# Reordering of the attention and GDN pre-processing block: delayed probability-value matmuls on PE, earlier softmax scaling on DVE, moved SiLU calls and fill order

A Trainium2 kernel in raw Bass, reviewed for correctness before it was run.

## The reference

~~~python
import math
import jax, jax.numpy as jnp
from jax import lax
import numpy as np
D_MODEL = 1024
BATCH = 1
SEQ = 256
DEPTH = 2
GRID_W = 64
ROPE_THETA = 10000.0
NORM_EPS = 1e-6
Q_BLOCK = 128
GDN_HEADS = 4
GDN_DK = 128
GDN_DV = 128
GDN_CONV = 5
GDN_CHUNK = 64
DIFF_HEADS = 4
DIFF_DQK = 64
DIFF_DV = 2 * DIFF_DQK
GQA_HEADS = 8
GQA_KV = 2
GQA_DH = 64
N_BRANCH = 3
GDN_W = GDN_HEADS * GDN_DV
DIFF_W = DIFF_HEADS * DIFF_DV
GQA_W = GQA_HEADS * GQA_DH
GDN_QKV = GDN_HEADS * (2 * GDN_DK + GDN_DV)
IN_SIZES = (
    GDN_QKV,
    GDN_W,
    2 * GDN_HEADS,
    2 * GDN_HEADS,
    DIFF_HEADS * 2 * DIFF_DQK,
    DIFF_HEADS * 2 * DIFF_DQK,
    DIFF_W,
    GQA_HEADS * GQA_DH,
    GQA_KV * GQA_DH,
    GQA_KV * GQA_DH,
    N_BRANCH * D_MODEL,
)
IN_COLS = sum(IN_SIZES)
N_GROUPS = 4
EXPERTS_PER_GROUP = 8
N_EXPERTS = N_GROUPS * EXPERTS_PER_GROUP
TOPK = 2
EXPERT_FF = 512
MOE_BLOCK = 256
kernel_name = 'hybrid_gdn_diff_axialgqa_hiermoe_encoder'
def _rmsnorm(x, w):
    xf = x.astype(jnp.float32)
    y = xf * lax.rsqrt(jnp.mean(xf * xf, axis=-1, keepdims=True) + NORM_EPS)
    return (y * w.astype(jnp.float32)).astype(x.dtype)
def _l2norm(x):
    return x * lax.rsqrt(jnp.sum(x * x, axis=-1, keepdims=True) + NORM_EPS)
def _split_cols(p):
    idx = []
    acc = 0
    for s in IN_SIZES[:-1]:
        acc += s
        idx.append(acc)
    return jnp.split(p, idx, axis=-1)
def _rope_tables(pos, dim):
    inv = 1.0 / (ROPE_THETA ** (jnp.arange(0, dim, 2, dtype=jnp.float32) / dim))
    ang = pos.astype(jnp.float32)[:, None] * inv[None, :]
    ang = jnp.concatenate([ang, ang], axis=-1)
    return (jnp.cos(ang), jnp.sin(ang))
def _apply_rope(x, cos, sin):
    c = cos[:, None, :].astype(x.dtype)
    s = sin[:, None, :].astype(x.dtype)
    half = x.shape[-1] // 2
    rot = jnp.concatenate([-x[..., half:], x[..., :half]], axis=-1)
    return x * c + rot * s
def _axial_rope(x, cos_r, sin_r, cos_c, sin_c):
    half = x.shape[-1] // 2
    return jnp.concatenate([_apply_rope(x[..., :half], cos_r, sin_r),
                            _apply_rope(x[..., half:], cos_c, sin_c)], axis=-1)
def _to_qblocks(x):
    b, s = x.shape[:2]
    x = x.reshape((b, s // Q_BLOCK, Q_BLOCK) + x.shape[2:])
    return jnp.moveaxis(x, 1, 0)
def _from_qblocks(y):
    nb, b, qb = y.shape[:3]
    return jnp.moveaxis(y, 0, 1).reshape((b, nb * qb) + y.shape[3:])
def _short_conv(x, w):
    c = x.shape[-1]
    pad = GDN_CONV // 2
    return lax.conv_general_dilated(x, w[:, None, :].astype(x.dtype), window_strides=(1,),
                                    padding=[(pad, pad)], dimension_numbers=('NWC', 'WIO', 'NWC'),
                                    feature_group_count=c)
def _gated_delta_chunked(q, k, v, beta, g):
    bsz, nh, s, dk = q.shape
    dv = v.shape[-1]
    c = GDN_CHUNK
    n = s // c
    q = q.reshape(bsz, nh, n, c, dk) * (dk ** -0.5)
    k = k.reshape(bsz, nh, n, c, dk)
    v = v.reshape(bsz, nh, n, c, dv)
    beta = beta.reshape(bsz, nh, n, c)
    gc = jnp.cumsum(g.reshape(bsz, nh, n, c), axis=-1)
    idx = jnp.arange(c)
    incl = idx[:, None] >= idx[None, :]
    strict = idx[:, None] > idx[None, :]
    decay = jnp.exp(jnp.where(incl, gc[..., :, None] - gc[..., None, :], -jnp.inf))
    kb = k * beta[..., None]
    lmat = jnp.where(strict, jnp.einsum('bhnid,bhnjd->bhnij', kb, k) * decay, 0.0)
    tmat = lmat + jnp.eye(c, dtype=jnp.float32)
    rhs = jnp.concatenate([v * beta[..., None], kb * jnp.exp(gc)[..., None]], axis=-1)
    sol = lax.linalg.triangular_solve(tmat, rhs, left_side=True, lower=True, unit_diagonal=True)
    u, w = sol[..., :dv], sol[..., dv:]
    intra = jnp.einsum('bhnid,bhnjd->bhnij', q, k) * decay
    q_dec = q * jnp.exp(gc)[..., None]
    k_dec = k * jnp.exp(gc[..., -1:] - gc)[..., None]
    g_last = jnp.exp(gc[..., -1])
    xs = (jnp.moveaxis(u, 2, 0), jnp.moveaxis(w, 2, 0), jnp.moveaxis(intra, 2, 0),
          jnp.moveaxis(q_dec, 2, 0), jnp.moveaxis(k_dec, 2, 0), jnp.moveaxis(g_last, 2, 0))
    def step(state, inp):
        u_n, w_n, intra_n, qd_n, kd_n, gl_n = inp
        v_new = u_n - jnp.einsum('bhck,bhkv->bhcv', w_n, state)
        o_n = jnp.einsum('bhck,bhkv->bhcv', qd_n, state) + jnp.einsum('bhij,bhjv->bhiv', intra_n, v_new)
        state = state * gl_n[..., None, None] + jnp.einsum('bhck,bhcv->bhkv', kd_n, v_new)
        return state, o_n
    s0 = jnp.zeros((bsz, nh, dk, dv), jnp.float32)
    _, o = lax.scan(step, s0, xs)
    return jnp.moveaxis(o, 0, 2).reshape(bsz, nh, s, dv)
def _gdn_mixer(qkv, z, b_raw, a_raw, conv_w, a_log, dt_bias, norm_w):
    bsz, s, _ = qkv.shape
    qkv = jax.nn.silu(_short_conv(qkv, conv_w))
    q, k, v = jnp.split(qkv, [GDN_HEADS * GDN_DK, 2 * GDN_HEADS * GDN_DK], axis=-1)
    def heads(t, d):
        return jnp.transpose(t.reshape(bsz, s, GDN_HEADS, d).astype(jnp.float32), (0, 2, 1, 3))
    q = _l2norm(heads(q, GDN_DK))
    k = _l2norm(heads(k, GDN_DK))
    v = heads(v, GDN_DV)
    beta = jax.nn.sigmoid(b_raw.astype(jnp.float32)).reshape(bsz, s, 2, GDN_HEADS)
    g = -jnp.exp(a_log.astype(jnp.float32)) * jax.nn.softplus(
        a_raw.astype(jnp.float32).reshape(bsz, s, 2, GDN_HEADS) + dt_bias.astype(jnp.float32))
    beta = jnp.transpose(beta, (2, 0, 3, 1))
    g = jnp.transpose(g, (2, 0, 3, 1))
    o_fwd = _gated_delta_chunked(q, k, v, beta[0], g[0])
    fl = lambda t: jnp.flip(t, axis=2)
    o_bwd = fl(_gated_delta_chunked(fl(q), fl(k), fl(v), fl(beta[1]), fl(g[1])))
    o = jnp.transpose(o_fwd + o_bwd, (0, 2, 1, 3))
    o = _rmsnorm(o, norm_w) * jax.nn.silu(z.astype(jnp.float32).reshape(bsz, s, GDN_HEADS, GDN_DV))
    return o.reshape(bsz, s, GDN_W).astype(qkv.dtype)
def _diff_mixer(q, k, v, lam_vecs, norm_w, lambda_init, cos, sin):
    bsz, s, _ = q.shape
    q = _apply_rope(q.reshape(bsz, s, 2 * DIFF_HEADS, DIFF_DQK), cos, sin)
    q = q.reshape(bsz, s, DIFF_HEADS, 2, DIFF_DQK) * (DIFF_DQK ** -0.5)
    k = _apply_rope(k.reshape(bsz, s, 2 * DIFF_HEADS, DIFF_DQK), cos, sin)
    k = k.reshape(bsz, s, DIFF_HEADS, 2, DIFF_DQK)
    v = v.reshape(bsz, s, DIFF_HEADS, DIFF_DV)
    lv = lam_vecs.astype(jnp.float32)
    lam = jnp.exp(jnp.sum(lv[0] * lv[1])) - jnp.exp(jnp.sum(lv[2] * lv[3])) + lambda_init
    def block(qb):
        sc = jnp.einsum('bqhmd,bshmd->bhmqs', qb, k).astype(jnp.float32)
        p = jax.nn.softmax(sc, axis=-1)
        pd = (p[:, :, 0] - lam * p[:, :, 1]).astype(v.dtype)
        return jnp.einsum('bhqs,bshe->bqhe', pd, v)
    o = _from_qblocks(lax.map(block, _to_qblocks(q)))
    o = _rmsnorm(o, norm_w) * (1.0 - lambda_init)
    return o.reshape(bsz, s, DIFF_W)
def _gqa_mixer(q, k, v, qn_w, kn_w, cos_r, sin_r, cos_c, sin_c):
    bsz, s, _ = q.shape
    q = _rmsnorm(q.reshape(bsz, s, GQA_HEADS, GQA_DH), qn_w)
    k = _rmsnorm(k.reshape(bsz, s, GQA_KV, GQA_DH), kn_w)
    v = v.reshape(bsz, s, GQA_KV, GQA_DH)
    q = _axial_rope(q, cos_r, sin_r, cos_c, sin_c) * (GQA_DH ** -0.5)
    k = _axial_rope(k, cos_r, sin_r, cos_c, sin_c)
    q = q.reshape(bsz, s, GQA_KV, GQA_HEADS // GQA_KV, GQA_DH)
    def block(qb):
        sc = jnp.einsum('bqkgd,bskd->bkgqs', qb, k).astype(jnp.float32)
        p = jax.nn.softmax(sc, axis=-1).astype(v.dtype)
        return jnp.einsum('bkgqs,bskd->bqkgd', p, v)
    o = _from_qblocks(lax.map(block, _to_qblocks(q)))
    return o.reshape(bsz, s, GQA_W)
def _hier_moe(h, wg, bg, we, be, w1, w3, w2):
    bsz, s, d = h.shape
    t = bsz * s
    ht = h.reshape(t, d)
    gprob = jax.nn.softmax((ht @ wg).astype(jnp.float32) + bg.astype(jnp.float32), axis=-1)
    gp, gidx = lax.top_k(gprob, 1)
    elog = ((ht @ we).astype(jnp.float32) + be.astype(jnp.float32)).reshape(t, N_GROUPS, EXPERTS_PER_GROUP)
    elog = jnp.take_along_axis(elog, gidx[:, :, None], axis=1)[:, 0]
    ep, eidx = lax.top_k(jax.nn.softmax(elog, axis=-1), TOPK)
    ep = ep / jnp.sum(ep, axis=-1, keepdims=True)
    weights = (gp * ep).astype(h.dtype)
    expert_id = (gidx * EXPERTS_PER_GROUP + eidx).astype(jnp.int32)
    a = t * TOPK
    p_len = ((a + N_EXPERTS * (MOE_BLOCK - 1) + MOE_BLOCK - 1) // MOE_BLOCK) * MOE_BLOCK
    n_blocks = p_len // MOE_BLOCK
    flat_e = expert_id.reshape(-1)
    flat_w = weights.reshape(-1)
    flat_t = jnp.repeat(jnp.arange(t, dtype=jnp.int32), TOPK)
    order = jnp.argsort(flat_e)
    se = flat_e[order]
    counts = jnp.bincount(flat_e, length=N_EXPERTS).astype(jnp.int32)
    start = jnp.cumsum(counts) - counts
    pcounts = ((counts + MOE_BLOCK - 1) // MOE_BLOCK) * MOE_BLOCK
    pend = jnp.cumsum(pcounts)
    pstart = pend - pcounts
    dest = pstart[se] + (jnp.arange(a, dtype=jnp.int32) - start[se])
    tok_buf = jnp.full((p_len,), t, jnp.int32).at[dest].set(flat_t[order])
    w_buf = jnp.zeros((p_len,), h.dtype).at[dest].set(flat_w[order])
    blk_e = jnp.minimum(jnp.searchsorted(pend, jnp.arange(n_blocks, dtype=jnp.int32) * MOE_BLOCK, side='right'),
                        N_EXPERTS - 1)
    x_pad = jnp.concatenate([ht, jnp.zeros((1, d), h.dtype)], axis=0)
    xb = x_pad[tok_buf].reshape(n_blocks, MOE_BLOCK, d)
    def expert_block(args):
        xblk, e = args
        return (jax.nn.silu(xblk @ w1[e]) * (xblk @ w3[e])) @ w2[e]
    yb = lax.map(expert_block, (xb, blk_e)).reshape(p_len, d) * w_buf[:, None]
    out = jnp.zeros((t + 1, d), h.dtype).at[tok_buf].add(yb)[:t]
    return out.reshape(bsz, s, d)
def setup_inputs(seed: int = 0) -> dict:
    key = jax.random.key(seed)
    ks = jax.random.split(key, 32)
    f32 = jnp.float32
    nrm = lambda k, shape, scale: jax.random.normal(k, shape, f32) * scale
    gain = lambda k, shape: 1.0 + 0.02 * jax.random.normal(k, shape, f32)
    lo, hi = math.log(0.001), math.log(0.1)
    dt = jnp.exp(jax.random.uniform(ks[5], (DEPTH, 2, GDN_HEADS), f32) * (hi - lo) + lo)
    return {
        'x': jax.random.normal(ks[0], (BATCH, SEQ, D_MODEL), f32),
        'attn_norm_w': gain(ks[1], (DEPTH, D_MODEL)),
        'w_in': nrm(ks[2], (DEPTH, D_MODEL, IN_COLS), D_MODEL ** -0.5),
        'gdn_conv_w': nrm(ks[3], (DEPTH, GDN_CONV, GDN_QKV), GDN_CONV ** -0.5),
        'gdn_a_log': jnp.log(jax.random.uniform(ks[4], (DEPTH, 2, GDN_HEADS), f32, 1.0, 16.0)),
        'gdn_dt_bias': dt + jnp.log(-jnp.expm1(-dt)),
        'gdn_norm_w': gain(ks[6], (DEPTH, GDN_DV)),
        'diff_lambda': nrm(ks[7], (DEPTH, 4, DIFF_DQK), 0.1),
        'diff_norm_w': gain(ks[8], (DEPTH, DIFF_DV)),
        'gqa_q_norm_w': gain(ks[9], (DEPTH, GQA_DH)),
        'gqa_k_norm_w': gain(ks[10], (DEPTH, GQA_DH)),
        'w_branch_a': nrm(ks[11], (DEPTH, GDN_W, D_MODEL), GDN_W ** -0.5),
        'w_branch_b': nrm(ks[12], (DEPTH, DIFF_W, D_MODEL), DIFF_W ** -0.5),
        'w_branch_c': nrm(ks[13], (DEPTH, GQA_W, D_MODEL), GQA_W ** -0.5),
        'w_out': nrm(ks[14], (DEPTH, D_MODEL, D_MODEL), D_MODEL ** -0.5),
        'ffn_norm_w': gain(ks[15], (DEPTH, D_MODEL)),
        'router_group_w': nrm(ks[16], (DEPTH, D_MODEL, N_GROUPS), D_MODEL ** -0.5),
        'router_group_b': nrm(ks[17], (DEPTH, N_GROUPS), 0.01),
        'router_expert_w': nrm(ks[18], (DEPTH, D_MODEL, N_EXPERTS), D_MODEL ** -0.5),
        'router_expert_b': nrm(ks[19], (DEPTH, N_EXPERTS), 0.01),
        'expert_w_gate': nrm(ks[20], (DEPTH, N_EXPERTS, D_MODEL, EXPERT_FF), D_MODEL ** -0.5),
        'expert_w_up': nrm(ks[21], (DEPTH, N_EXPERTS, D_MODEL, EXPERT_FF), D_MODEL ** -0.5),
        'expert_w_down': nrm(ks[22], (DEPTH, N_EXPERTS, EXPERT_FF, D_MODEL), EXPERT_FF ** -0.5),
        'final_norm_w': gain(ks[23], (D_MODEL,)),
    }
def reference(x, attn_norm_w, w_in, gdn_conv_w, gdn_a_log, gdn_dt_bias, gdn_norm_w, diff_lambda,
              diff_norm_w, gqa_q_norm_w, gqa_k_norm_w, w_branch_a, w_branch_b, w_branch_c, w_out,
              ffn_norm_w, router_group_w, router_group_b, router_expert_w, router_expert_b,
              expert_w_gate, expert_w_up, expert_w_down, final_norm_w):
    bsz, s, _ = x.shape
    rows = s // GRID_W
    row = jnp.broadcast_to(jnp.arange(rows)[:, None], (rows, GRID_W)).reshape(s)
    col = jnp.broadcast_to(jnp.arange(GRID_W)[None, :], (rows, GRID_W)).reshape(s)
    cos1, sin1 = _rope_tables(jnp.arange(s), DIFF_DQK)
    cos_r, sin_r = _rope_tables(row, GQA_DH // 2)
    cos_c, sin_c = _rope_tables(col, GQA_DH // 2)
    for l in range(DEPTH):
        lambda_init = 0.8 - 0.6 * math.exp(-0.3 * l)
        h = _rmsnorm(x, attn_norm_w[l])
        (g_qkv, g_z, g_b, g_a, d_q, d_k, d_v, c_q, c_k, c_v, gate_raw) = _split_cols(h @ w_in[l])
        y_a = _gdn_mixer(g_qkv, g_z, g_b, g_a, gdn_conv_w[l], gdn_a_log[l], gdn_dt_bias[l], gdn_norm_w[l])
        y_b = _diff_mixer(d_q, d_k, d_v, diff_lambda[l], diff_norm_w[l], lambda_init, cos1, sin1)
        y_c = _gqa_mixer(c_q, c_k, c_v, gqa_q_norm_w[l], gqa_k_norm_w[l], cos_r, sin_r, cos_c, sin_c)
        gates = jax.nn.sigmoid(gate_raw.astype(jnp.float32)).astype(x.dtype).reshape(bsz, s, N_BRANCH, D_MODEL)
        merged = (gates[:, :, 0] * (y_a @ w_branch_a[l]) + gates[:, :, 1] * (y_b @ w_branch_b[l])
                  + gates[:, :, 2] * (y_c @ w_branch_c[l]))
        x = x + merged @ w_out[l]
        x = x + _hier_moe(_rmsnorm(x, ffn_norm_w[l]), router_group_w[l], router_group_b[l],
                          router_expert_w[l], router_expert_b[l], expert_w_gate[l], expert_w_up[l],
                          expert_w_down[l])
    return _rmsnorm(x, final_norm_w)
_drawn_inputs = setup_inputs
def setup_inputs(seed=0):
    import zlib
    import numpy as np
    out = dict(_drawn_inputs(seed))
    spreads = {}
    factors = {'gqa_q_norm_w': 6.479,
     'gqa_k_norm_w': 8.0,
     'router_group_b': 4.273,
     'router_expert_b': 3.296,
     'final_norm_w': 2.905}
    for name, (base, spread) in spreads.items():
        noise = np.random.default_rng([zlib.crc32(name.encode()), seed]).standard_normal(out[name].shape)
        drawn = base * np.exp(spread * noise) if base else spread * noise
        out[name] = __import__('jax').numpy.asarray(drawn.astype(out[name].dtype))
    for name, factor in factors.items():
        out[name] = (out[name] * factor).astype(out[name].dtype)
    return out
~~~

## The kernel before

This version passed the check below.

Parts that the change does not touch are left out, as marked.

~~~python
import concourse.bass as bass
from concourse import mybir
from contextlib import ExitStack
import math
F32 = mybir.dt.float32
I32 = mybir.dt.int32
ALU = mybir.AluOpType
ACT = mybir.ActivationFunctionType
AX = mybir.AxisListType
P = 128
D_MODEL = 1024
SEQ = 256
NT = SEQ // P
KC = D_MODEL // P
EPS = 1e-6
HEADS = 4
DH = 128
TAPS = 5
N_EXPERTS = 32
N_GROUPS = 4
PER_GROUP = 8
FF = 512
CAP = 32
ROUNDS = SEQ // CAP
SETS = 3
JOBS = 48
LEVELS = 7
SCALE = 64 ** -0.5
C_Q, C_Z, C_BA, C_DQ, C_DK, C_DV, C_CQ, C_CKV, C_GATE = 0, 1536, 2048, 2064, 2576, 3088, 3600, 4112, 4368
RING = 6
U_DQ, U_DK, U_DV, U_CQ, U_CKV, U_GQ, U_GK, U_GV, U_Z = range(9)
ORDER = (2, 1, 0)
U_GATE0, U_BRANCH, U_GATE1 = (9, 12, 15), (10, 13, 16), (11, 14, 17)
U_OUT = 18
N_FIXED = 20
K_IDENT, K_ONES, K_UF, K_UB, K_SF, K_SB = (128 * n for n in range(6))
K_LEVEL0 = 768
K_LEVEL = K_LEVEL0 + 2 * 128
K_COSD = K_LEVEL + 2 * LEVELS * 64
K_SIND, K_COSG, K_SING = K_COSD + 128, K_COSD + 256, K_COSD + 384
K_IOTA = K_COSD + 512
K_LAM = K_IOTA + SEQ
K_THR = K_LAM + 4
K_FOLD = K_THR + 8
K_HALF = K_FOLD + 64
K_INDEX = K_HALF + 8
K_ALL = K_INDEX + 1
def shape_constants():
    import numpy as np
    c = np.zeros((P, K_ALL), np.float32)
    r, j = np.arange(P)[:, None], np.arange(P)[None, :]
    c[:, K_IDENT:K_IDENT + P] = r == j
    c[:, K_ONES:K_ONES + P] = 1
# ... lines 54 to 65 left out
    def rope(pos, dim):
        inv = np.float32(1.0) / np.power(np.float32(10000.0), np.arange(0, dim, 2, dtype=np.float32) / np.float32(dim))
        ang = pos.astype(np.float32)[:, None] * inv[None, :].astype(np.float32)
        cos, sin = np.cos(ang), np.sin(ang)
        return np.concatenate([cos, cos], 1), np.concatenate([-sin, sin], 1)
# ... lines 71 to 82 left out
    c[:, K_THR + ROUNDS - 1] = 1e9
    m = np.arange(64)[None, :]
    c[:, K_FOLD:K_FOLD + 64] = (r % 32 == m % 32) & ((r >= 64) == (m >= 32))
    c[:, K_HALF:K_HALF + 8] = -0.5
    c[:, K_INDEX] = np.arange(P)
    return c
def encoder_trunk(nc, x, attn_norm_w, w_in, gdn_conv_w, gdn_a_log, gdn_dt_bias, gdn_norm_w, diff_lambda, diff_norm_w,
# ... lines 90 to 94 left out
    def sb(name, cols, dt=F32):
        return top.enter_context(nc.sbuf_tensor(name, [P, cols], dt))
# ... lines 97 to 105 left out
    ps = [top.enter_context(nc.psum_tensor(f"ps{i}", [P, 512], F32)) for i in range(8)]
# ... lines 107 to 121 left out
    X = view(x_sb, 0, NT, D_MODEL)
    HT = view(hT, 0, KC, SEQ)
    XN = view(xn, 0, NT, D_MODEL)
# ... lines 125 to 167 left out
    idx = top.enter_context(nc.sbuf_tensor("idx", [P, NT * 8], mybir.dt.uint32))
# ... lines 169 to 176 left out
    jobtab = top.enter_context(nc.sbuf_tensor("jobtab", [P, 2 * JOBS], I32))[:, :].rearrange("p (a j) -> p a j", a=2)
# ... lines 178 to 193 left out
    QT, KT = view(arena, 8960, HEADS, SEQ), view(arena, 9984, HEADS, SEQ)
    yb, yc = view(xn, 0, NT, 512), view(xn, 1024, NT, 512)
    LT = view(arena, 0, 4, HEADS, P)
    INT = view(arena, 2048, 4, HEADS, P)
    DI = view(arena, 4096, 4, HEADS, P)
    DT = view(arena, 6144, 4, HEADS, P)
    E = view(arena, 11040, 4, HEADS, P)
    YM = view(arena, 11040, 4, HEADS, 64)
# ... lines 202 to 233 left out
    def sem(name):
        names[name] = top.enter_context(nc.semaphore(name))
# ... lines 236 to 238 left out
    (m_sel, m_gathered, m_rows, m_turned, m_xg, m_tw, m_selwT, m_gu, m_p, m_fold, m_sg, m_hid, m_d0, m_d1, m_y0, m_y1, m_end, m_scattered, m_chain, m_jobs, m_jobs_turned) = (
        sem("m_" + n) for n in ("selected", "gathered", "rows_copied", "rows_turned", "xg", "selw_turned", "selwT", "gate_up", "gate_up_copied", "folded",
                                "silu", "hidden", "down0", "down1", "y0", "y1", "end", "scattered", "chain", "jobs", "jobs_turned"))
    m_land = [sem(f"expert_landed{n}") for n in range(3 * SETS)]
    expert_sems = [name for name in names if name.startswith(("m_", "expert_landed"))]
    def unit_landed(eng, u):
        eng.wait_ge(landed[u % RING], 16 * (u // RING + 1))
    def load_unit(sp, l, u):
# ... lines 247 to 252 left out
        if u in U_BRANCH:
            w = (w_branch_a, w_branch_b, w_branch_c)[ORDER[U_BRANCH.index(u)]]
            src = w[bass.ds(l, 1)].rearrange("o (c p) n -> p (o c) n", p=P)
            dst = slot(u).rearrange("p (c n) -> p c n", c=4)
# ... lines 257 to 303 left out
    def norm_dve(v, squares, root, xn_ready):
# ... lines 305 to 308 left out
        for t in range(NT):
            v.tensor_scalar(XN[:, t], X[:, t], rstd[:, t:t + 1], None, ALU.mult).then_inc(xn_ready, 1)
    def transpose_pe(pe, src, ready, turned, banks):
        pe.wait_ge(ready, NT)
# ... lines 313 to 318 left out
    def scaled_act(act, turned, gain, done, banks):
        for j in (0, 2):
            act.wait_ge(turned, j + 1)
            for c in (2 * j, 2 * j + 1):
                ins = act.activation(HT[:, c], banks[j][:, (c % 2) * SEQ:(c % 2 + 1) * SEQ], ACT.Copy,
                                     scale=1.0 if gain is None else gain[:, c:c + 1])
            ins.then_inc(done, 1)
    def scaled_dve(v, turned, gain, done, banks):
        for j in (1, 3):
            v.wait_ge(turned, j + 1)
            for c in (2 * j, 2 * j + 1):
                src = banks[j][:, (c % 2) * SEQ:(c % 2 + 1) * SEQ]
                if gain is None:
                    ins = v.tensor_copy(HT[:, c], src)
                else:
                    ins = v.tensor_scalar(HT[:, c], src, gain[:, c:c + 1], None, ALU.mult)
            ins.then_inc(done, 1)
    s_in = top.enter_context(nc.semaphore("inputs_landed"))
# ... lines 337 to 342 left out
    with nc.Fori(0, depth) as l:
# ... lines 344 to 399 left out
        with nc.Block() as block:
# ... lines 401 to 405 left out
            def _(pe):
                def heads(i):
                    n = roped.index(i)
                    u, t = items[i]
                    pe.wait_ge(b_rope, n + 1)
# ... lines 411 to 436 left out
            def _(act):
                def heads_out(i):
                    n = roped.index(i)
                    u, t = items[i]
                    dst = {U_DQ: dqT, U_DK: dkT, U_CQ: cqT, U_CKV: ckT}[u]
# ... lines 442 to 445 left out
                for i, (u, t) in enumerate(items):
                    if u in (U_CQ, U_CKV):
                        act.wait_ge(b_proj, i + 1)
                        n = 512 if u == U_CQ else 128
                        m = i - items.index((U_CQ, 0))
                        if m >= 2:
                            act.wait_ge(b_rope, roped.index(i) - 1)
                        act.activation(squares[:, m % 2, 0:n], ps[i % 4][:, 0:n], ACT.Square).then_inc(b_sq, 1)
                    if u == U_DV:
# ... lines 455 to 460 left out
            def _(v):
# ... lines 462 to 464 left out
                for i, (u, t) in enumerate(items):
                    src = ps[i % 4]
                    v.wait_ge(b_proj, i + 1)
                    if u == U_DV:
                        v.wait_ge(b_dvc, t + 1)
                        v.sem_inc(b_free, 1)
                        continue
                    n = roped.index(i)
                    if n >= 2:
                        v.wait_ge(b_turned, n - 1)
# ... lines 475 to 496 left out
                                        bcast(w.unsqueeze(1), [P, nh, 64]), ALU.mult)
                        if u == U_CKV:
                            v.tensor_copy(cv[:, t], src[:, 128:256])
                        link(v.tensor_reduce(hss[:, 0:nh], squares[:, (n_sq - 1) % 2, 0:nh * 64].rearrange("p (h d) -> p h d", d=64), AX.X, ALU.add))
                        v.sem_inc(b_free, 1)
                        ask(v.tensor_scalar(hrs[:, 0:nh], hss[:, 0:nh], 1.0 / 64, EPS, ALU.mult, ALU.add))
                        tmp = gqa_tmp[:, 0:nh * 64]
                        sin4 = sin.rearrange("p (g a d) -> p g a d", a=2, d=16)
                        for a in range(2):
                            for g in range(2):
                                ins = v.tensor_tensor(tmp.rearrange("p (h g a d) -> p h g a d", g=2, a=2, d=16)[:, :, g, a],
                                                qw.rearrange("p (h g a d) -> p h g a d", g=2, a=2, d=16)[:, :, g, 1 - a],
                                                bcast(sin4[:, g, a].unsqueeze(1), [P, nh, 16]), ALU.mult)
                        link(ins)
                        link(v.tensor_tensor(qw.rearrange("p (h d) -> p h d", d=64), qw.rearrange("p (h d) -> p h d", d=64),
                                             bcast(cos.unsqueeze(1), [P, nh, 64]), ALU.mult))
                        link(v.tensor_tensor(tmp, tmp, qw, ALU.add))
                        got()
                        if u == U_CQ:
                            v.tensor_tensor(rb_.rearrange("p (h d) -> p h d", d=64), tmp.rearrange("p (h d) -> p h d", d=64),
                                            bcast(hrs[:, 0:8].unsqueeze(2), [P, 8, 64]), ALU.mult).then_inc(b_rope, 1)
                        else:
                            for a in range(2):
                                ins = v.tensor_tensor(rb_[:, 0:256].rearrange("p (h a d) -> p h a d", a=2, d=64)[:, :, a],
                                                      tmp.rearrange("p (h d) -> p h d", d=64),
                                                      bcast(hrs[:, 0:2].unsqueeze(2), [P, 2, 64]), ALU.mult)
                            ins.then_inc(b_rope, 1)
                v.wait_ge(b_ba, 1)
                v.tensor_copy(bar, ps[6][:, 0:32].rearrange("p (t n) -> p t n", t=NT))
            @block.gpsimd
            def _(pool):
                roots(pool, b_asked, b_root, [hrs[:, 0:8], hrs[:, 0:8], hrs[:, 0:2], hrs[:, 0:2]])
        c_score, c_max, c_exp, c_prob = sem("c_scores"), sem("c_max"), sem("c_exp"), sem("c_probs")
        c_turned, c_pT, c_pv, c_y, c_chain, c_achain = (sem("c_" + n) for n in ("turned", "probsT", "pv", "y", "chain", "act_chain"))
        d_fill, d_empty, d_conv, d_silu, d_sq, d_norm, d_zero = (sem("d_" + n) for n in ("fill", "empty", "conv", "silu", "squares", "norm", "zero"))
        d_asked, d_root = sem("d_root_asked"), sem("d_root")
        g_dve, g_act = sem("g_dve"), sem("g_act")
        STEPS = 8
        first_fill = [s if s < 4 else 4 + 2 * (s - 4) for s in range(STEPS + 1)]
        pieces = [[("proj", 0, 0), ("proj", 0, 1)], [("proj", 1, 0), ("proj", 1, 1)], [("tok", 0, 0), ("tok", 0, 1), ("proj", 2, 0)],
                  [("proj", 2, 1), ("tok", 1, 0), ("tok", 1, 1)], [], [("tok", 2, 0), ("tok", 2, 1), ("back", 0, 0), ("back", 0, 1)],
                  [("back", 1, 0), ("back", 1, 1)], []]
        fills_at = {k: n for n, k in enumerate(k for step in pieces for k in step)}
        def filled(kind, g):
            return fills_at[kind, g, 1] + 1
        tok = (qtok, ktok, vtok)
        used_at.update({U_GQ + g: (d_fill, filled("proj", g)) for g in range(3)})
        with nc.Block() as block:
            @block.sync
            def _(sp):
                for u in range(RING + 5, RING + 8):
                    load_unit(sp, l, u)
            @block.tensor
            def _(pe):
                def scores(s):
                    if s >= 2:
                        pe.wait_ge(c_exp, s - 1)
                    for m in range(2):
                        half = slice(64 * m, 64 * m + 64)
                        q, k = (dqT[half, s], dkT[half, s]) if s < 4 else (cqT[half, s - 4], ckT[half, (s - 4) // 2])
                        for t in range(NT):
                            ins = pe.matmul(ps[2 * (s % 2) + m][:, t * SEQ:(t + 1) * SEQ], q[:, t * P:(t + 1) * P], k,
                                            start=True, stop=True)
                    ins.then_inc(c_score, 1)
                def turn(s, m, f):
                    pe.wait_ge(c_prob, s + 1)
                    if f:
                        pe.wait_ge(c_pT, f)
                    for t in range(NT):
                        for kt in range(NT):
                            ins = pe.transpose(ps[4][:, kt * SEQ + t * P:kt * SEQ + (t + 1) * P],
                                               probs[:, s % 2, m, t, kt * P:(kt + 1) * P], ident)
                    ins.then_inc(c_turned, 1)
                def weighted(s, m, f):
                    pe.wait_ge(c_pT, f + 1)
                    if s:
                        pe.wait_ge(c_y, s)
                    for t in range(NT):
                        for kt in range(NT):
                            if s < 4:
                                o, val = ps[5][:, t * P:(t + 1) * P], dv[:, kt, s * P:(s + 1) * P]
                            else:
                                kv = (s - 4) // 2
                                o, val = ps[5][:, (2 * t + m) * 64:(2 * t + m + 1) * 64], cv[:, kt, kv * 64:(kv + 1) * 64]
                            ins = pe.matmul(o, probsT[:, f % 2, kt, t * P:(t + 1) * P], val, start=(kt == 0), stop=(kt == NT - 1))
                    ins.then_inc(c_pv, 1)
                def fill(kind, g, w):
                    f = fills_at[kind, g, w]
                    bank = ps[6 + f % 2]
                    if f >= 2:
                        pe.wait_ge(d_empty, f - 1)
                    if kind == "proj":
                        if w == 0:
                            unit_landed(pe, U_GQ + g)
                        for h in (2 * w, 2 * w + 1):
                            for c in range(KC):
                                ins = pe.matmul(bank[:, (h % 2) * SEQ:(h % 2 + 1) * SEQ],
                                                unit8(U_GQ + g)[:, c, h * DH:(h + 1) * DH], HT[:, c],
                                                start=(c == 0), stop=(c == KC - 1))
                    elif kind == "tok":
                        pe.wait_ge(d_silu, g + 1)
                        for h in range(HEADS):
                            ins = pe.transpose(bank[:, h * DH:(h + 1) * DH], conv[:, g % 2, h, w * P:(w + 1) * P], ident)
                    else:
                        pe.wait_ge(d_norm, g + 1)
                        for h in range(HEADS):
                            ins = pe.transpose(bank[:, h * P:(h + 1) * P], tok[g][:, w, h], ident)
                    ins.then_inc(d_fill, 1)
                scores(0)
                scores(1)
                for s in range(STEPS):
                    for piece in pieces[s]:
                        fill(*piece)
                    for m in range(1 if s < 4 else 2):
                        f = first_fill[s] + m
                        turn(s, m, f)
                        if m == 0 and s + 2 < STEPS:
                            scores(s + 2)
                        weighted(s, m, f)
            @block.scalar
            def _(act):
                alink = chain(act, c_achain)
                act.activation(beta.rearrange("p d t h -> p t d h"), bar[:, :, 0:8].rearrange("p t (d h) -> p t d h", d=2),
                               ACT.Sigmoid)
                act.activation(aexp, a_log, ACT.Exp).then_inc(g_act, 1)
                act.wait_ge(g_dve, 1)
                act.activation(lexp, lsum, ACT.Exp)
                act.activation(sp_b, sp_b, ACT.Exp, scale=-1.0).then_inc(g_act, 1)
                act.wait_ge(g_dve, 2)
                act.activation(sp_b, sp_b, ACT.Ln).then_inc(g_act, 1)
                def exps(s):
                    act.wait_ge(c_max, s + 1)
                    if s >= 2:
                        act.wait_ge(c_turned, first_fill[s - 1])
                    for m in range(2):
                        for t in range(NT):
                            ins = act.activation(probs[:, s % 2, m, t], ps[2 * (s % 2) + m][:, t * SEQ:(t + 1) * SEQ], ACT.Exp,
                                                 bias=nmx[:, s % 2, 2 * m + t:2 * m + t + 1], scale=SCALE,
                                                 accum_out=rsum[:, s % 2, 2 * m + t:2 * m + t + 1])
                    ins.then_inc(c_exp, 1)
                def empty(kind, g, w):
                    f = fills_at[kind, g, w]
                    act.wait_ge(d_fill, f + 1)
                    bank = ps[6 + f % 2]
                    if kind == "proj":
                        if g == 2 and w == 0:
                            act.wait_ge(d_conv, 1)
                        dst, src = pad[:, g % 2, 2 * w:2 * w + 2, 2:2 + SEQ], bank[:, :].rearrange("p (h t) -> p h t", h=2)
                    elif kind == "tok":
                        dst, src = tok[g][:, w], bank[:, :].rearrange("p (h d) -> p h d", h=HEADS)
                    else:
                        if g == 0 and w == 0:
                            act.wait_ge(d_conv, 3)
                        dst, src = (QT, KT)[g][:, :, w * P:(w + 1) * P], bank[:, :].rearrange("p (h t) -> p h t", h=HEADS)
                    act.activation(dst, src, ACT.Copy).then_inc(d_empty, 1)
                def silu(g):
                    act.wait_ge(d_conv, g + 1)
                    act.activation(conv[:, g % 2], conv[:, g % 2], ACT.Silu).then_inc(d_silu, 1)
                def square(g):
                    act.wait_ge(d_empty, filled("tok", g))
                    act.activation(conv_flat[:, g % 2], tok[g].rearrange("p t h d -> p (t h d)"),
                                   ACT.Square).then_inc(d_sq, 1)
                exps(0)
                exps(1)
                for s in range(STEPS):
                    for piece in pieces[s]:
                        empty(*piece)
                        if piece in (("tok", 0, 1), ("tok", 1, 1)):
                            square(piece[1])
                    if s in (1, 2, 4):
                        silu((1, 2, 4).index(s))
                    for m in range(1 if s < 4 else 2):
                        f = first_fill[s] + m
                        act.wait_ge(c_turned, f + 1)
                        if f >= 2:
                            act.wait_ge(c_pv, f - 1)
                        act.activation(probsT[:, f % 2].rearrange("p k q -> p (k q)"), ps[4][:, :], ACT.Copy).then_inc(c_pT, 1)
                    if s + 2 < STEPS:
                        exps(s + 2)
            @block.vector
            def _(v):
                link = chain(v, c_chain)
                ask, got = root_asker(v, d_asked, d_root)
                for b in range(2):
                    v.memset(pad[:, b, :, 0:2], 0.0)
                    v.memset(pad[:, b, :, SEQ + 2:SEQ + 4], 0.0)
                link(v.tensor_tensor(lprod, lamv[:, :, 0], lamv[:, :, 1], ALU.mult))
                v.tensor_reduce(lsum, lprod, AX.X, ALU.add)
                link(v.tensor_tensor(sp_a.rearrange("p d t h -> p t d h"), bar[:, :, 8:16].rearrange("p t (d h) -> p t d h", d=2),
                                     bcast(dt_bias.rearrange("p (d h) -> p d h", d=2).unsqueeze(1), [P, NT, 2, HEADS]), ALU.add))
                v.scalar_tensor_tensor(sp_b, sp_a, -1.0, sp_a, ALU.mult, ALU.max).then_inc(g_dve, 1)
                def maxima(s):
                    v.wait_ge(c_score, s + 1)
                    for m in range(2):
                        ins = v.tensor_reduce(mx[:, s % 2, 2 * m:2 * m + 2],
                                              ps[2 * (s % 2) + m][:, :].rearrange("p (t k) -> p t k", t=NT), AX.X, ALU.max)
                    link(ins)
                    v.tensor_scalar(nmx[:, s % 2], mx[:, s % 2], -SCALE, None, ALU.mult).then_inc(c_max, 1)
                maxima(0)
                maxima(1)
                v.wait_ge(g_act, 2)
                link(v.tensor_scalar(sp_b, sp_b, 1.0, None, ALU.add))
                v.sem_inc(g_dve, 1)
                link(v.tensor_tensor(nlam, lexp[:, 1:2], lexp[:, 0:1], ALU.subtract))
                link(v.tensor_tensor(nlam, nlam, cst[:, bass.ds(l * 2 + K_LAM, 1)], ALU.subtract))
                v.wait_ge(g_act, 3)
                link(v.scalar_tensor_tensor(sp_a, sp_a, 0.0, sp_b, ALU.max, ALU.add))
                for t in range(NT):
                    ins = v.tensor_tensor(gg[:, :, t], sp_a[:, :, t], aexp.rearrange("p (d h) -> p d h", d=2), ALU.mult)
                link(ins)
                v.tensor_scalar(gg, gg, -1.0, None, ALU.mult)
                def convolve(g):
                    v.wait_ge(d_empty, filled("proj", g))
                    if g == 2:
                        v.wait_ge(d_fill, filled("tok", 0))
                    for k in range(TAPS):
                        for h in range(HEADS):
                            w = convw[:, k * 12 + g * HEADS + h:k * 12 + g * HEADS + h + 1]
                            src = pad[:, g % 2, h, k:k + SEQ]
                            if k == 0:
                                ins = v.tensor_scalar(conv[:, g % 2, h], src, w, None, ALU.mult)
                            else:
                                ins = v.scalar_tensor_tensor(conv[:, g % 2, h], src, w, conv[:, g % 2, h], ALU.mult, ALU.add)
                        if k < TAPS - 1:
                            link(ins)
                    ins.then_inc(d_conv, 1)
                def l2norm(g):
                    v.wait_ge(d_sq, g + 1)
                    link(v.tensor_reduce(qss, conv_flat[:, g % 2].rearrange("p (t h d) -> p t h d", t=NT, h=HEADS), AX.X, ALU.add))
                    ask(v.tensor_scalar(qrs, qss, EPS, None, ALU.add))
                    got()
                    if g == 0:
                        link(v.tensor_scalar(qrs, qrs, DH ** -0.5, None, ALU.mult))
                    v.tensor_tensor(tok[g], tok[g], bcast(qrs.unsqueeze(3), [P, NT, HEADS, DH]), ALU.mult).then_inc(d_norm, 1)
                def weigh(s):
                    b = s % 2
                    v.wait_ge(c_exp, s + 1)
                    if s >= 4:
                        v.reciprocal(rinv[:, b], rsum[:, b]).then_inc(c_prob, 1)
                        return
                    link(v.reciprocal(rinv[:, b], rsum[:, b]))
                    link(v.tensor_scalar(rl[:, b], rinv[:, b, 2:4], nlam, None, ALU.mult))
                    for t in range(NT):
                        ins = v.tensor_scalar(probs[:, b, 1, t], probs[:, b, 1, t], rl[:, b, t:t + 1], None, ALU.mult)
                    link(ins)
                    for t in range(NT):
                        ins = v.scalar_tensor_tensor(probs[:, b, 0, t], probs[:, b, 0, t], rinv[:, b, t:t + 1], probs[:, b, 1, t],
                                                     ALU.mult, ALU.add)
                    ins.then_inc(c_prob, 1)
                work = {0: lambda: convolve(0), 1: lambda: convolve(1), 2: lambda: l2norm(0), 3: lambda: convolve(2), 4: lambda: l2norm(1)}
                weigh(0)
                for s in range(STEPS):
                    b = s % 2
                    v.wait_ge(c_pv, first_fill[s + 1])
                    if s < 4:
                        v.tensor_copy(yb[:, :, s * P:(s + 1) * P], ps[5][:, 0:SEQ].rearrange("p (t e) -> p t e", t=NT)).then_inc(c_y, 1)
                    else:
                        v.wait_ge(c_prob, s + 1)
                        for m in range(2):
                            h = 2 * (s - 4) + m
                            ins = v.tensor_tensor(yc[:, :, h * 64:(h + 1) * 64],
                                                  ps[5][:, 0:256].rearrange("p (t m e) -> p t m e", t=NT, m=2)[:, :, m],
                                                  bcast(rinv[:, b, 2 * m:2 * m + 2].unsqueeze(2), [P, NT, 64]), ALU.mult)
                        ins.then_inc(c_y, 1)
                    if s + 2 < STEPS:
                        maxima(s + 2)
                    if s + 1 < STEPS:
                        weigh(s + 1)
                    if s in work:
                        work[s]()
            @block.gpsimd
            def _(pool):
                roots(pool, d_asked, d_root, [qrs, qrs])
        e_gc, e_gcc, e_gr, e_kk, e_d, e_e, e_m = (sem("e_" + n) for n in ("gc", "gc_copied", "gc_rows", "kk", "diff", "exp", "masked"))
        e_lt, e_y, e_ym, e_z, e_upd, e_chain = (sem("e_" + n) for n in ("lt", "y", "ym", "z", "updated", "chain"))
        e_u, e_v, e_kd, e_s, e_sc, e_ks, e_r, e_o, e_oa, e_osq, e_small, e_int = (
            sem("e_" + n) for n in ("u", "v", "kd", "s", "s_copied", "ks", "r", "o", "oa", "osq", "small", "qk_masked"))
        e_asked, e_root = sem("e_root_asked"), sem("e_root")
        ybank = [ps[1], ps[2], ps[3], ps[4]]
        zbank, tbank = [ps[5], ps[6]], [ps[7], ps[0]]
        e_t, e_dt = sem("e_inverse_turned"), sem("e_dt")
        kkbank, qkbank = [ps[5], ps[6]], [ps[7], ps[0]]
        def heads3(bank):
            return bank[:, :].rearrange("p (h i) -> p h i", h=HEADS)
        def per_head(cols):
            return bcast(cols.unsqueeze(2), [P, HEADS, P])
        def columns(m, direction, n):
            if len(m.shape) == 2:
                return m.rearrange("p (b a s) -> p b a s", a=2, s=1 << n)[:, :, direction]
            return m.rearrange("p h (b a s) -> p h b a s", a=2, s=1 << n)[:, :, :, direction]
        def all_heads(m):
            return bcast(m.unsqueeze(1), [P, HEADS, P])
        with nc.Block() as block:
            @block.tensor
            def _(pe):
                def turn_inverse(k):
                    G = k % 4
                    pe.wait_ge(e_upd, k + 1)
                    if k >= 2:
                        pe.wait_ge(e_dt, k - 1)
                    for h in range(HEADS):
                        ins = pe.transpose(tbank[G % 2][:, h * P:(h + 1) * P], DI[:, G, h], ident)
                    ins.then_inc(e_t, 1)
                for d in range(2):
                    pe.matmul(ps[0][:, 8 * d:8 * d + 8], cum[d], gg[:, d].rearrange("p t h -> p (t h)"), start=True, stop=True)
                pe.matmul(ps[0][:, 16:32], ones, gg.rearrange("p d t h -> p (d t h)"), start=True, stop=True).then_inc(e_gc, 1)
                for G in range(4):
# ... lines 804 to 908 left out
            def _(v):
# ... lines 910 to 958 left out
                for d in range(2):
                    t = 1 - d
                    G = 2 * d + t
# ... lines 962 to 985 left out
        with nc.Block() as block:
# ... lines 987 to 994 left out
            def _(pe):
                def turn(src, banks):
                    for h in range(HEADS):
                        for t in range(NT):
# ... lines 999 to 1002 left out
                for t in range(NT):
                    for c in range(KC):
                        ins = pe.matmul(ps[t][:, :], HT[:, c, t * P:(t + 1) * P], unit8(U_Z)[:, c], start=(c == 0), stop=(c == KC - 1))
                    ins.then_inc(f_z, 1)
                turn(yc, ps[2:4])
                pe.wait_ge(f_yn, 1)
                turn(yb, ps[4:6])
                pe.wait_ge(f_ya, 1)
                turn(oa.rearrange("p t h e -> p t (h e)"), ps[6:8])
                pe.wait_ge(f_y, 3)
                for i, (k, n, t) in enumerate(merges):
# ... lines 1014 to 1075 left out
        with nc.Block() as block:
# ... lines 1077 to 1118 left out
            def _(act):
                scaled_act(act, h_t, None, h_tc, ps[0:4])
                act.wait_ge(h_x, 4)
                norm_act(act, h_sq)
# ... lines 1123 to 1130 left out
            def _(v):
                link = chain(v, h_chain)
                v.memset(gpad, -3e38)
                scaled_dve(v, h_t, None, h_tc, ps[0:4])
                for n in range(2):
                    for t in range(NT):
# ... lines 1137 to 1146 left out
                link(ins)
                v.tensor_scalar(ngm, gmax8[:, :, 0], -1.0, None, ALU.mult).then_inc(h_gm, 1)
                for t in range(NT):
                    ins = v.max_index(idx3[:, t], gmax8[:, t], gpad[:, t])
                link(ins)
                link(v.tensor_copy(idxf, idx3))
                for t in range(NT):
                    ins = v.tensor_scalar(goh[:, t], cst[:, K_IOTA:K_IOTA + 8], idxf[:, t, 0:1], None, ALU.is_equal)
                link(ins)
                link(v.tensor_scalar(goh, goh, -1.0, 1e30, ALU.add, ALU.mult))
# ... lines 1157 to 1169 left out
                for t in range(NT):
                    v.tensor_scalar(hot0[:, t], cst[:, K_IOTA:K_IOTA + N_EXPERTS], idxf[:, t, 0:1], None, ALU.is_equal)
                    ins = v.tensor_scalar(hot1[:, t], cst[:, K_IOTA:K_IOTA + N_EXPERTS], idxf[:, t, 1:2], None, ALU.is_equal)
                link(ins)
                v.tensor_tensor(assigned, hot0, hot1, ALU.add).then_inc(h_a, 1)
                v.wait_ge(h_ge, 1)
                v.wait_ge(h_ev, 1)
                v.tensor_scalar(esum, e1, 1.0, None, ALU.add)
                link(v.reciprocal(gprob, gsum))
                link(v.reciprocal(esum, esum))
                link(v.tensor_tensor(w01[:, :, 0], gprob, esum, ALU.mult))
                link(v.tensor_tensor(w01[:, :, 1], w01[:, :, 0], e1, ALU.mult))
                for t in range(NT):
                    ins = v.tensor_scalar(hotw[:, t], hot0[:, t], w01[:, t, 0:1], None, ALU.mult)
                link(ins)
                for t in range(NT):
# ... lines 1186 to 1188 left out
                link(v.scalar_tensor_tensor(posn, ps[5][:, 0:64].rearrange("p (t e) -> p t e", t=NT), 1.0, assigned, ALU.add, ALU.mult))
                v.tensor_scalar(posn, posn, -1.0, None, ALU.add)
                link(v.tensor_copy(cnt[:, :], ps[5][:, 64:96]))
                link(v.tensor_tensor(over, bcast(cnt[:, :].unsqueeze(2), [P, N_EXPERTS, 8]),
                                     bcast(cst[:, K_THR:K_THR + 8].unsqueeze(1), [P, N_EXPERTS, 8]), ALU.is_gt))
                link(v.tensor_reduce(nbf[:, :], over, AX.X, ALU.add))
                link(v.tensor_scalar(nbf[:, :], nbf[:, :], 1.0, None, ALU.add))
                v.tensor_copy(nbi[:, :], nbf[:, :])
            @block.gpsimd
# ... lines 1198 to 1201 left out
        def jobs(eng, body):
            J = eng.alloc_register("jobs")
# ... lines 1204 to 1215 left out
        with nc.Block() as block:
# ... lines 1217 to 1240 left out
            def _(pe):
                def gather(J):
# ... lines 1243 to 1248 left out
                    ins.then_inc(m_gathered, 1)
                def turn(J):
                    pe.wait_ge(m_rows, J)
                    for h in range(2):
# ... lines 1253 to 1261 left out
                def job(J, i, k, r):
# ... lines 1263 to 1279 left out
                    ins.then_inc(m_fold, 1)
                    turn(pe.snap(J + 1))
                    scatter(J)
                    pe.wait_ge(m_hid, J)
# ... lines 1284 to 1292 left out
                gather(1)
                turn(1)
                pe.wait_ge(m_jobs, 1)
                for n in range(2):
# ... lines 1297 to 1316 left out
            def _(v):
                def select(e, r):
                    for t in range(NT):
                        ins = v.tensor_scalar(sel[:, t], cst[:, bass.ds(r * CAP + K_IOTA, CAP)], posn[:, t, bass.ds(e, 1)], None, ALU.is_equal)
                    ins.then_inc(m_sel, 1)
                def gained(J):
# ... lines 1323 to 1331 left out
                select(0, 0)
                index = cst[:, K_INDEX:K_INDEX + 1]
                link = chain(v, m_chain)
                link(v.tensor_tensor_scan(jend, cst[:, K_ONES:K_ONES + N_EXPERTS], nbf, 0.0, ALU.mult, ALU.add))
                v.tensor_scalar(jcmp[:, 0], jend, index, None, ALU.is_le)
                link(v.tensor_tensor(jstart, jend, nbf, ALU.subtract))
                gained(1)
                link(v.scalar_tensor_tensor(jcmp[:, 1], jstart, index, jstart, ALU.is_le, ALU.mult))
                link(v.tensor_reduce(jf[:, 0:1], jcmp[:, 0], AX.X, ALU.add))
                v.tensor_scalar(jf[:, 0:1], jf[:, 0:1], float(N_EXPERTS - 1), None, ALU.min)
                link(v.tensor_reduce(jf[:, 1:2], jcmp[:, 1], AX.X, ALU.max))
                link(v.tensor_tensor(jf[:, 1:2], index, jf[:, 1:2], ALU.subtract))
                v.tensor_scalar(jf[:, 1:2], jf[:, 1:2], float(ROUNDS - 1), None, ALU.min).then_inc(m_jobs, 1)
                v.wait_ge(m_jobs_turned, 1)
                link(v.tensor_copy(jobtab[0:1], bank_c[0:1, 256:512].rearrange("p (a j) -> p a j", a=2)[:, :, 0:JOBS]))
# ... lines 1347 to 1368 left out
    z_sq, z_asked, z_root, z_w, z_out, z_y = (top.enter_context(nc.semaphore("z_" + n)) for n in ("squares", "root_asked", "root", "gain", "stored", "y"))
# ... lines 1370 to 1393 left out
_INS = ['x', 'attn_norm_w', 'w_in', 'gdn_conv_w', 'gdn_a_log', 'gdn_dt_bias', 'gdn_norm_w', 'diff_lambda', 'diff_norm_w',
# ... lines 1395 to 1397 left out
_OUTS = [((1, SEQ, D_MODEL), 'float32')]
def kernel(**inputs):
# ... lines 1400 to 1405 left out
    for name in _INS:
        a = _np.ascontiguousarray(inputs[name])
        arrays[f"in_{name}_dram"] = a
        args.append(nc.dram_tensor(f"in_{name}_dram", a.shape, _mybir.dt.from_np(a.dtype), kind="ExternalInput").ap())
    c = shape_constants()
    arrays["consts_dram"] = c
    args.append(nc.dram_tensor("consts_dram", c.shape, _mybir.dt.from_np(c.dtype), kind="ExternalInput").ap())
    for i, (shape, dtype) in enumerate(_OUTS):
        dt = _mybir.dt.from_np(_np.dtype(dtype))
        args.append(nc.dram_tensor(f"out_{i}_dram", shape, dt, kind="ExternalOutput").ap())
# ... lines 1416 to 1420 left out
~~~

## The change

The change software-pipelines the block that runs eight softmax steps beside the GDN projection, convolution and transpose work. PE now issues `weighted` one turn late, so the next probability transpose and score matmuls cover the wait for the `probsT` copy. DVE scales the next step's probabilities and finds the maxima of the step after that before it waits for the current output. ACT runs each SiLU after the score exponentials of its step, and `("proj", 2, 0)` goes ahead of the q transposes so that PE has work while the SiLU finishes.

~~~diff
--- before.py
+++ after.py
@@ -532,9 +532,9 @@
         d_asked, d_root = sem("d_root_asked"), sem("d_root")
         g_dve, g_act = sem("g_dve"), sem("g_act")
         STEPS = 8
         first_fill = [s if s < 4 else 4 + 2 * (s - 4) for s in range(STEPS + 1)]
-        pieces = [[("proj", 0, 0), ("proj", 0, 1)], [("proj", 1, 0), ("proj", 1, 1)], [("tok", 0, 0), ("tok", 0, 1), ("proj", 2, 0)],
+        pieces = [[("proj", 0, 0), ("proj", 0, 1)], [("proj", 1, 0), ("proj", 1, 1)], [("proj", 2, 0), ("tok", 0, 0), ("tok", 0, 1)],
                   [("proj", 2, 1), ("tok", 1, 0), ("tok", 1, 1)], [], [("tok", 2, 0), ("tok", 2, 1), ("back", 0, 0), ("back", 0, 1)],
                   [("back", 1, 0), ("back", 1, 1)], []]
         fills_at = {k: n for n, k in enumerate(k for step in pieces for k in step)}
         def filled(kind, g):
@@ -603,17 +603,20 @@
                             ins = pe.transpose(bank[:, h * P:(h + 1) * P], tok[g][:, w, h], ident)
                     ins.then_inc(d_fill, 1)
                 scores(0)
                 scores(1)
+                before = None
                 for s in range(STEPS):
                     for piece in pieces[s]:
                         fill(*piece)
                     for m in range(1 if s < 4 else 2):
-                        f = first_fill[s] + m
-                        turn(s, m, f)
+                        turn(s, m, first_fill[s] + m)
                         if m == 0 and s + 2 < STEPS:
                             scores(s + 2)
-                        weighted(s, m, f)
+                        if before is not None:
+                            weighted(*before)
+                        before = (s, m, first_fill[s] + m)
+                weighted(*before)
             @block.scalar
             def _(act):
                 alink = chain(act, c_achain)
                 act.activation(beta.rearrange("p d t h -> p t d h"), bar[:, :, 0:8].rearrange("p t (d h) -> p t d h", d=2),
@@ -655,25 +658,28 @@
                 def square(g):
                     act.wait_ge(d_empty, filled("tok", g))
                     act.activation(conv_flat[:, g % 2], tok[g].rearrange("p t h d -> p (t h d)"),
                                    ACT.Square).then_inc(d_sq, 1)
+                silu_early, silu_late = {}, {1: 0, 2: 1, 4: 2}
                 exps(0)
                 exps(1)
                 for s in range(STEPS):
                     for piece in pieces[s]:
                         empty(*piece)
                         if piece in (("tok", 0, 1), ("tok", 1, 1)):
                             square(piece[1])
-                    if s in (1, 2, 4):
-                        silu((1, 2, 4).index(s))
+                    if s in silu_early:
+                        silu(silu_early[s])
                     for m in range(1 if s < 4 else 2):
                         f = first_fill[s] + m
                         act.wait_ge(c_turned, f + 1)
                         if f >= 2:
                             act.wait_ge(c_pv, f - 1)
                         act.activation(probsT[:, f % 2].rearrange("p k q -> p (k q)"), ps[4][:, :], ACT.Copy).then_inc(c_pT, 1)
                     if s + 2 < STEPS:
                         exps(s + 2)
+                    if s in silu_late:
+                        silu(silu_late[s])
             @block.vector
             def _(v):
                 link = chain(v, c_chain)
                 ask, got = root_asker(v, d_asked, d_root)
@@ -746,8 +752,12 @@
                 work = {0: lambda: convolve(0), 1: lambda: convolve(1), 2: lambda: l2norm(0), 3: lambda: convolve(2), 4: lambda: l2norm(1)}
                 weigh(0)
                 for s in range(STEPS):
                     b = s % 2
+                    if s + 1 < STEPS:
+                        weigh(s + 1)
+                    if s + 2 < STEPS:
+                        maxima(s + 2)
                     v.wait_ge(c_pv, first_fill[s + 1])
                     if s < 4:
                         v.tensor_copy(yb[:, :, s * P:(s + 1) * P], ps[5][:, 0:SEQ].rearrange("p (t e) -> p t e", t=NT)).then_inc(c_y, 1)
                     else:
@@ -757,12 +767,8 @@
                             ins = v.tensor_tensor(yc[:, :, h * 64:(h + 1) * 64],
                                                   ps[5][:, 0:256].rearrange("p (t m e) -> p t m e", t=NT, m=2)[:, :, m],
                                                   bcast(rinv[:, b, 2 * m:2 * m + 2].unsqueeze(2), [P, NT, 64]), ALU.mult)
                         ins.then_inc(c_y, 1)
-                    if s + 2 < STEPS:
-                        maxima(s + 2)
-                    if s + 1 < STEPS:
-                        weigh(s + 1)
                     if s in work:
                         work[s]()
             @block.gpsimd
             def _(pool):
~~~

## The check

The check is the build for the chip, then a run in the instruction-level simulator with its race detector on. The run must end, and the outputs must be finite and agree with the reference within bounds. The ways it can end:

A. it passes
B. a data race: two accesses to the same memory (SBUF, PSUM or DRAM) that nothing orders, a PSUM bank conflict among them
C. a semaphore race: a wait that different increments can meet, or an increment or clear that is not ordered with a wait and can change what the wait sees
D. deadlock or hang: instructions wait on each other for ever, whether the build finds the cycle, the simulator stops, or the run times out
E. NaN or inf turns up in an output or on the way
F. wrong values: finite, but they differ from the reference by more than the check allows
G. a read of memory that was never written or still holds another tile's data, or an access out of bounds
H. the build refuses the kernel: no space, an operand or instruction that the hardware rules do not allow, or a check of the builder such as low-precision accumulation
I. the chip stops the program with an error

## The review, before the run

**Progress.** This is the largest risk, because three in-order queues were reordered together.
- Step 0: DVE runs `weigh(1)` (`c_exp>=2`, from the two leading `exps`). It then runs `maxima(2)` (`c_score>=3`), which PE supplies in its step 0 after `turn(0)`, needing only `c_prob>=1`. DVE next waits `c_pv>=1`. PE reaches that in its step 1 after `turn(1)` (`c_prob>=2`, `c_pT>=1`) and `scores(3)` (`c_exp>=2`), all already available.
- Step 2 on PE: fill 6 needs `d_empty>=5`, so ACT must finish its step 1. That takes `exps(3)` (`c_max>=4`) and `silu(0)` (`d_conv>=1`). DVE supplies both after `c_pv>=1` and `c_score>=4`, which PE's step 1 gave.
- Step 3: `("tok",1,0)` needs `d_silu>=2`, so ACT needs `c_max>=5`, `c_turned>=3` and `d_conv>=2`. PE's step 2 gives `c_score=5` and `c_pv=2`.
- Step 5: `d_silu>=3` needs `exps(6)` and `convolve(2)`. PE's step 4 gives `c_score=7`, `c_turned=6` and `c_pv=5`.
- Step 6: `d_norm>=2` needs `y(4)` at `c_pv>=6`, issued in PE's step 5.
- The tail call `weighted(*before)` brings `c_pv` to 12. No cycle found.

**Fill numbering.** The new order is P00 0, P01 1, P10 2, P11 3, P20 4, T00 5, T01 6, P21 7, T10 8, T11 9. `filled("tok",0)` becomes 7, and `filled("proj",2)` stays 8. `square`, `convolve` and `used_at` all derive from it. PE and ACT walk the same list, so `d_empty>=f-1` still frees the right one of `ps[6]` and `ps[7]`.

**pad and conv.** P20 overwrites `pad[:,0]` after `act.wait_ge(d_conv, 1)`. `convolve(2)` overwrites `conv[:,0]` after `d_fill>=7`, which includes T01, and after `l2norm(0)` consumed the squares. The moved SiLUs keep their `d_conv` waits, and PE waits on `d_silu`. The other engines use the other half meanwhile.

**PSUM.**
- `ps[4]`: the next turn waits `c_pT>=f`.
- `ps[5]`: `weighted(s)` waits `c_y>=s`, and `y(s)` waits for both heads through `first_fill[s+1]`.
- `ps[0:4]`: `scores(s)` waits `c_exp>=s-1`, and those exponentials followed the maxima.
- Only the issue position of `weighted` moved. Its fill order did not, so `probsT` reuse under `c_pv>=f-1` holds.

**probs, rsum, nmx.** `exps(s)` waits `c_turned>=first_fill[s-1]`, so the previous user of the slot has been through `weigh` and transposed. `maxima(s+2)` rewrites `nmx` after `c_exp>=s+2`.

**Least trusted: `rinv`.** `weigh(s+1)` writes the opposite half from the one `y(s)` reads, which is right. However, `weigh(s+2)` now follows `y(s)` without passing through `y(s+1)`.
- `weigh(6)` after `y(4)` is separated by the links in `l2norm(1)`.
- `weigh(7)` after `y(5)` has no work item between. Its `c_exp>=8` derives from `c_max>=8` and `c_turned>=8`, neither of which implies `y(5)`.
- Two DVE reads of `rinv[:,1]` are therefore followed by a DVE write ordered only by queue order.

That is a write after a read on one engine. The Trainium skill's "PSUM — Partial Sum Buffer" calls the VectorE queue strict FIFO. The hazard documented in "VectorE: DVE Perf Modes" is a read after a write, which this is not. A detector that demands a semaphore even here would report it. The read after the write stays covered by `v.wait_ge(c_prob, s + 1)`, whose increments all come from DVE in order.

**Numerics, shapes and space.** The arithmetic, operand shapes and allocations are unchanged. `before` carries `(s, m, f)`, so the value slice and output columns stay matched.

Chances: A 0.66, B 0.23, C 0.02, D 0.04, E 0.005, F 0.02, G 0.01, H 0.01, I 0.005.

Forecast: A

## The result

The version failed with a data race.

~~~text
RaceCondition: Single-core race (core 0)
WRITE(small) without proper synchronization with prior op READ(small) which is DVE instruction #209, but this WRITE is only synchronized with DVE instructions through #208.
Prior Instruction I-1361 : DVE TensorTensor wait:S[c_probs]>=6 out=[dt.float32@xn_set+1152:[[2048, 128], [512, 2], [1, 64]]] in=[dt.float32@ps5_set:[[512, 128], [128, 2], [1, 64]], dt.float32@small_set+398:[[768, 128], [1, 2], [0, 64]]] op=AluOpType.mult 
Current Instruction I-1364 : DVE Reciprocal wait:S[c_exp]>=8 out=[dt.float32@small_set+398:[[768, 128], [1, 4]]] in=[dt.float32@small_set+390:[[768, 128], [1, 4]]]  update:S[c_probs]++1
~~~

## The repair

A later version passed the same check. Against the failing version:

~~~diff
--- before.py
+++ after.py
@@ -731,18 +731,20 @@
                     link(v.tensor_reduce(qss, conv_flat[:, g % 2].rearrange("p (t h d) -> p t h d", t=NT, h=HEADS), AX.X, ALU.add))
                     ask(v.tensor_scalar(qrs, qss, EPS, None, ALU.add))
                     got()
                     if g == 0:
                         link(v.tensor_scalar(qrs, qrs, DH ** -0.5, None, ALU.mult))
                     v.tensor_tensor(tok[g], tok[g], bcast(qrs.unsqueeze(3), [P, NT, HEADS, DH]), ALU.mult).then_inc(d_norm, 1)
                 def weigh(s):
                     b = s % 2
                     v.wait_ge(c_exp, s + 1)
+                    if s >= 2:
+                        v.wait_ge(c_y, s - 1)
                     if s >= 4:
                         v.reciprocal(rinv[:, b], rsum[:, b]).then_inc(c_prob, 1)
                         return
                     link(v.reciprocal(rinv[:, b], rsum[:, b]))
                     link(v.tensor_scalar(rl[:, b], rinv[:, b, 2:4], nlam, None, ALU.mult))
                     for t in range(NT):
                         ins = v.tensor_scalar(probs[:, b, 1, t], probs[:, b, 1, t], rl[:, b, t:t + 1], None, ALU.mult)
                     link(ins)
                     for t in range(NT):
~~~

## Why

**The pair in the message.** The prior instruction waits `c_probs>=6`. In the output loop that wait is `v.wait_ge(c_prob, s + 1)`, so s = 5. Its output starts at column 1152 of `xn`. `yc` begins at 1024 and `h * 64` is 128, so h = 2 and m = 0. It reads `rinv[:, 1, 0:2]`, printed as `small_set+398`.

The current instruction is a Reciprocal that waits `c_exp>=8`. That is `v.wait_ge(c_exp, s + 1)` in `weigh(7)`. It writes `rinv[:, 1]`, four columns from the same offset 398. `rinv` has two halves chosen by `s % 2`, so steps 5 and 7 share one. The message is a write after a read on DVE that nothing but queue order separates.

**Why the old order passed.** Call the output work of step s, the one that increments `c_y`, y(s). Before the change each step ran y(s), then `maxima(s + 2)`, then `weigh(s + 1)`. `weigh(7)` waits `c_exp>=8`. ACT's `exps(7)` waits `c_max>=8`, and `maxima(7)` makes that increment. `maxima(7)` followed y(5) in the DVE queue, so the round trip through ACT showed that y(5) had finished. There were other proofs: the link inside `maxima(7)`, and y(6), which stood before `weigh(7)` and waits `c_pv>=10` from step 6's `weighted`, which itself waits `c_y>=6`.

**What the change did.** It moved both blocks above `v.wait_ge(c_pv, first_fill[s + 1])`:

- Step 5 is now `weigh(6)`, `maxima(7)`, y(5).
- Step 6 begins with `weigh(7)`, ahead of y(6). It follows y(5) directly, because `work` has no entry for 5.

The round trip still starts from `maxima(7)`, which now sits directly in front of y(5). This fits "only synchronized with DVE instructions through #208" against a prior instruction #209. #208 would be the `nmx` scaling that carries `c_max`; the listing that would confirm that number is not shown.

The other wait in `exps(7)`, `c_turned>=8`, comes from PE's turns of step 5. Those depend on `c_prob>=6`, not on y(5).

**Why other steps escape.** `rinv` is read by y(s) only for s >= 4. That leaves y(4) before `weigh(6)` and y(5) before `weigh(7)`. Between the first pair stands `l2norm(1)`, whose `link` and `got` calls come after y(4). For s < 4 the readers of `rinv` are in `weigh(s)` itself, and the link of `maxima(s + 2)` follows before `weigh(s + 2)` rewrites the half. Only the last pair is bare. The m = 1 read of y(5) is exposed in the same way; the message names only the m = 0 read.

**The repair.** It adds

`if s >= 2:`
`    v.wait_ge(c_y, s - 1)`

at the head of `weigh`. Each y(s) increments `c_y` once, on its last instruction, and only DVE increments it. y(s - 2) is increment number s - 1, so the wait asks exactly that y(s - 2) has finished, which for s = 6 and 7 is the previous reader of the same half. For `weigh(7)` it is `c_y>=6`, which y(5) supplies.

The wait cannot block for ever, because y(s - 2) is issued one step earlier in the same queue. It creates the missing completion order, so it is a cure and does not merely quiet the detector.

The repair has no other lines. Within them, the wait does no work on `rinv` for s from 2 to 5, and for s = 6 it repeats what `l2norm(1)` already gives. The reordered `pieces`, the delayed `weighted` and the moved SiLUs stay as they were, and the later version passed with them. They are not part of the fault.

## On a chip

Nothing shown settles it. The Trainium skill's "VectorE: DVE Perf Modes" page measures stale data for a read after a write on DVE without a semaphore, but reports no case of a later write overtaking an earlier read, and "PSUM — Partial Sum Buffer" calls the queue strict FIFO, so harm looks unlikely. If the write did overtake, heads of step 5 would be scaled by step 7's reciprocals, finite but wrong.

## The review in hindsight

The review found the very pair: "`weigh(7)` after `y(5)` has no work item between", and that its waits imply nothing about y(5). It gave B 0.23 and still forecast A.

"That is a write after a read on one engine" is right. What went wrong is the weight given to the strict FIFO argument after it. The review named a detector that demands a semaphore even here, but did not look in the code for signs of whether this one does.

The printed code argues otherwise. In the rope work, `link(ins)` stands between the multiplies that read `qw` into `tmp` and the instruction that overwrites `qw`. That next instruction does not touch `tmp`, so the link guards a write after a read on DVE. A kernel already run under this detector spends a link there.

The review saw that `weigh(s+2)` no longer passes through `y(s+1)`, but did not follow that to what it meant. Before the change `maxima(7)` and y(6) both stood between y(5) and `weigh(7)`, so the move removed an order the passing version had.

## What to carry to other kernels

When instructions move within one engine's queue, list for each reused buffer half the last read and the next write, and name the semaphore that proves the read finished. Such proof may come by accident, through a round trip by another engine that starts after the read; moving the start of that round trip ahead of the read removes it without touching any wait. This race detector also reports a write after a read by two compute instructions of one engine such as DVE, so queue order alone does not close such a pair. Check the last trips separately, where optional work that carried links is absent.
